# A change to a kernel

A Trainium2 kernel in raw Bass. Each change is traced through the code before it is run; then its result is given, and at the end why.

## The inputs

From the reference program:

~~~python
D_MODEL = 1024
BATCH = 1
SEQ = 128
DEPTH = 2
DEC_BATCH = 1
DEC_SEQ = 128
PAST_LEN = 128
GRID_W = 64
N_LAYERS_A = (DEPTH + 1) // 2
N_LAYERS_B = DEPTH // 2
A_HEADS = 8
A_DQK = 128
A_DV = 256
A_QK = A_HEADS * A_DQK
A_VW = A_HEADS * A_DV
A_IN_COLS = 2 * A_QK + 2 * A_VW + 4 * A_HEADS
A_CONV = 5
A_CHUNK = 64
B_CONV = 31
D_FF = 3584
N_EXPERTS = 8
TOP_K = 2
EPS = 1e-6
POS_THETA = 10000.0
kernel_name = 'hybrid_mlstm_conformer_diffusion_step'
_drawn_inputs = setup_inputs
def setup_inputs(seed: int = 0) -> dict:
    key = jax.random.key(seed)
    ks = jax.random.split(key, 32)
    nrm = lambda k, shape, s: jax.random.normal(k, shape, jnp.float32) * s
    gain = lambda k, shape: 1.0 + nrm(k, shape, 0.02)
    D = D_MODEL
    return {
        'x_prompt': nrm(ks[0], (BATCH, SEQ, D), 1.0),
        'x_sample': nrm(ks[1], (DEC_BATCH, DEC_SEQ, D), 1.0),
        'state_C': nrm(ks[2], (DEC_BATCH, N_LAYERS_A, 2, A_HEADS, A_DQK, A_DV), 0.5),
        'state_n': nrm(ks[3], (DEC_BATCH, N_LAYERS_A, 2, A_HEADS, A_DQK), 0.5),
        'state_m': nrm(ks[4], (DEC_BATCH, N_LAYERS_A, 2, A_HEADS), 1.0),
        'c': nrm(ks[5], (DEC_BATCH, D), 1.0),
        'c_ctx': nrm(ks[6], (D,), 1.0),
        'w_ada': nrm(ks[7], (DEPTH, D, 6 * D), 0.5 * D ** -0.5),
        'b_ada': nrm(ks[8], (DEPTH, 6 * D), 0.02),
        'norm_mix': gain(ks[9], (DEPTH, D)),
        'norm_ffn': gain(ks[10], (DEPTH, D)),
        'a_w_in': nrm(ks[11], (N_LAYERS_A, D, A_IN_COLS), D ** -0.5),
        'a_w_conv': nrm(ks[12], (N_LAYERS_A, A_CONV, 2 * A_QK), A_CONV ** -0.5),
        'a_b_gate': jnp.array([0.0, 3.0, 0.0, 3.0], jnp.float32)[None, :, None]
                    + nrm(ks[13], (N_LAYERS_A, 4, A_HEADS), 0.1),
        'a_gn': gain(ks[14], (N_LAYERS_A, A_VW)),
        'a_w_out': nrm(ks[15], (N_LAYERS_A, A_VW, D), A_VW ** -0.5),
        'b_w_pw1': nrm(ks[16], (N_LAYERS_B, D, 2 * D), D ** -0.5),
        'b_w_dw': nrm(ks[17], (N_LAYERS_B, B_CONV, D), B_CONV ** -0.5),
        'b_b_dw': nrm(ks[18], (N_LAYERS_B, D), 0.02),
        'b_norm': gain(ks[19], (N_LAYERS_B, D)),
        'b_w_pw2': nrm(ks[20], (N_LAYERS_B, D, D), D ** -0.5),
        'ff_w1': nrm(ks[21], (N_LAYERS_A, D, 2 * D_FF), D ** -0.5),
        'ff_w2': nrm(ks[22], (N_LAYERS_A, D_FF, D), D_FF ** -0.5),
        'moe_router': nrm(ks[23], (N_LAYERS_B, D, N_EXPERTS), D ** -0.5),
        'moe_w1': nrm(ks[24], (N_LAYERS_B, N_EXPERTS, D, 2 * D_FF), D ** -0.5),
        'moe_w2': nrm(ks[25], (N_LAYERS_B, N_EXPERTS, D_FF, D), D_FF ** -0.5),
        'norm_out': gain(ks[26], (D,)),
    }
def setup_inputs(seed=0):
    import zlib
    import numpy as np
    out = dict(_drawn_inputs(seed))
    spreads = {}
    factors = {'state_C': 4.525,
     'state_n': 8.0,
     'state_m': 6.698,
     'norm_ffn': 4.118,
     'a_gn': 6.973,
     'b_b_dw': 8.0,
     'b_norm': 6.695,
     'norm_out': 2.791}
    for name, (base, spread) in spreads.items():
        noise = np.random.default_rng([zlib.crc32(name.encode()), seed]).standard_normal(out[name].shape)
        drawn = base * np.exp(spread * noise) if base else spread * noise
        out[name] = __import__('jax').numpy.asarray(drawn.astype(out[name].dtype))
    for name, factor in factors.items():
        out[name] = (out[name] * factor).astype(out[name].dtype)
    return out
~~~

## The kernel

This version passes the check below. Parts that the changes do not touch are left out, as marked.

~~~python
import numpy as np
import concourse.bass as bass
from concourse import mybir
from contextlib import ExitStack
P = 128
D = 1024
KD = D // P
G = 2
T = G * P
HEADS = 8
DV = 256
DVA = DV + 1
# ... lines 13 to 16 left out
A_TAPS, B_TAPS = 5, 31
EPS = 1e-6
WORK = 17040
Q_SCALE = float(P) ** -0.5
ROWS = 32 * (DIR - 1) + HEADS
BIG = 1e30
# ... lines 23 to 34 stand in the diff
ST_FF = ST_OUT + N_OUT
ST_PW1 = ST_FF + FC
N_PW1 = 8
def ada_beside(s):
    return ADA_FIRST + ADA_MID + ADA_LAST * (s + 1) // N_PW1
def pw1_stage(s):
    return ST_PW1 + s + (ada_beside(s - 1) - ADA_FIRST - ADA_MID)
ST_PW2 = ST_PW1 + N_PW1 + ADA_LAST
# ... lines 43 to 67 left out
ITS = G * HEADS
V_ADA = 0
# ... lines 70 to 75 left out
V_BCONV = V_ACONV + A_TAPS * 2 * KD
V_COND = V_BCONV + B_TAPS * KD
V_ALL = V_COND + KD * G
C_ID = 0
# ... lines 80 to 89 left out
def mlstm_conformer_kernel(nc, vecs, consts, rowc, x_in, pos, w_gate, w_router, mix, ff, moe, c0, norm_out,
# ... lines 91 to 96 left out
    with ctx:
        def sb(name, *shape):
            return ctx.enter_context(nc.sbuf_tensor(name, list(shape), f32))
        def sem(name):
            return ctx.enter_context(nc.semaphore(name))
        ring = sb("ring", P, SLOTS, STAGE)
        x = sb("x", P, G, D)
        xn = sb("xn", P, G, D)
        hT = sb("hT", P, KD, T)
        gate_b = sb("gate_b", P, G * D)
        so = sb("so", P, 2 * HEADS, T)
        vec = sb("vec", P, V_ALL)
        cst = sb("cst", P, C_ALL)
# ... lines 110 to 116 stand in the diff
        scl = sb("scl", P, 4, KD, G)
        ss = sb("ss", P, G)
        rstd = sb("rstd", P, G)
        lnv = sb("lnv", P, G)
        small = sb("small", P, 16)
        root = sb("root", P, 4, G)
        f32r = mybir.dt.float32r
        first = ExitStack()
        plan_f = sb("plan_f", P, 8)
        plan = ctx.enter_context(nc.sbuf_tensor("plan", [1, 8], mybir.dt.int32))
        work = first.enter_context(nc.sbuf_tensor("work", [P, WORK], f32))
        at = [0]
        def carve(*shape, rows=P):
            n = int(np.prod(shape))
# ... lines 131 to 153 left out
        shared = at[0]
        tmp = carve(2, DIR, P)
        pe_ = carve(2, DIR, P)
        sT = carve(2, DIR, P)
        at[0] = shared
# ... lines 159 to 165 stand in the diff
        pad31 = carve(KD, G, P + B_TAPS - 1)
        cv = carve(KD, T)
        odd = carve(T)
# ... lines 169 to 172 left out
        assert at[0] <= WORK
        at[0] = 0
# ... lines 175 to 178 left out
        at[0] = 0
# ... lines 180 to 194 left out
        at[0] = 0
# ... lines 196 to 207 left out
        ident = cst[:, C_ID:C_ID + P]
# ... lines 209 to 226 left out
        ps = ctx.enter_context(nc.psum_tensor("ps", [P, 8, 512], f32))
        MODB, MISC, UB, YB, QB = 0, 1, 2, 4, 6
        LAST_BANKS = 0, 1, 7, 6
        vec_in, cst_in, x_in_s, pos_in, late_in = sem("vec_in"), sem("cst_in"), sem("x_in_s"), sem("pos_in"), sem("late_in")
# ... lines 231 to 242 stand in the diff
        memsets = sem("memsets")
        proj_out, conv_done, qk_exp, qk_done, so_ready = (sem("proj_out"), sem("conv_done"), sem("qk_exp"),
                                                          sem("qk_done"), sem("so_ready"))
        front, tmp_ready, p_ready, s_ready, kw_ready = (sem("front"), sem("tmp_ready"), sem("p_ready"),
                                                        sem("s_ready"), sem("kw_ready"))
        num_done, qc_used, num_used, hn_ready = sem("num_done"), sem("qc_used"), sem("num_used"), sem("hn_ready")
        c0_in = [sem("c0_in0"), sem("c0_in1")]
        c_stored = [sem("c_stored0"), sem("c_stored1")]
        m_stored, m_ready, y_stored = sem("m_stored"), sem("m_ready"), sem("y_stored")
        hT_back, og_ready = sem("hT_back"), sem("og_ready")
        gateb_psum, gateb_ready = sem("gateb_psum"), sem("gateb_ready")
        u_done, e_done, act_done = sem("u_done"), sem("e_done"), sem("act_done")
        glu_exp, glu_done, cv_ready, sq_ready, ssq_done = (sem("glu_exp"), sem("glu_done"), sem("cv_ready"),
                                                           sem("sq_ready"), sem("ssq_done"))
        rb_ready, z_ready, ez_ready, zs_ready = sem("rb_ready"), sem("z_ready"), sem("ez_ready"), sem("zs_ready")
        route_psum, route_gap, route_exp = sem("route_psum"), sem("route_gap"), sem("route_exp")
        fin_ready = sem("fin_ready")
        sel_ready, pos_psum, plan_ready = sem("sel_ready"), sem("pos_psum"), sem("plan_ready")
        htok_psum, htok_ready0, htok_ready1 = sem("htok_psum"), sem("htok_ready0"), sem("htok_ready1")
        pick_ready, gathered, picks_used = sem("pick_ready"), sem("gathered"), sem("picks_used")
        hg_hi_ready, hg_ready, back_ready = sem("hg_hi_ready"), sem("hg_ready"), sem("back_ready")
        y_ready, scattered, acc_added = sem("y_ready"), sem("scattered"), sem("acc_added")
        hi_ready, split_ready, front_used = sem("hi_ready"), sem("split_ready"), sem("front_used")
        hT_hi_ready, hT_lo_ready = sem("hT_hi_ready"), sem("hT_lo_ready")
        hid_turned, hid_hi_ready, hid_ready = sem("hid_turned"), sem("hid_hi_ready"), sem("hid_ready")
# ... lines 268 to 270 left out
        def ada_stage(a):
            if a < ADA_FIRST:
                return a
            if a < ADA_FIRST + ADA_MID:
                return ST_ADA + a - ADA_FIRST
            s = next(s for s in range(N_PW1) if a < ada_beside(s))
# ... lines 277 to 282 stand in the diff
                def one(n, row, j):
                    sp.wait_ge(stage_used, n - SLOTS + 1)
                    sp.dma_start(ring[:, slot(base + j), 0:width],
                                 src[bass.ds(row, 1), :, :].rearrange("o p n -> (o p) n")
# ... lines 287 to 296 left out
            sp.dma_start(vec[:, :], vecs).then_inc(vec_in, 16)
# ... lines 298 to 309 left out
            for m in range(SLOTS):
                sp.wait_ge(stage_used, ST_MOE + m - SLOTS + 1)
# ... lines 312 to 318 left out
            with sp.Fori(0, items) as k:
                e = sp.value_load(plan[0:1, bass.ds(k + 1, 1)], min_val=0, max_val=EXPERTS - 1)
                with sp.Fori(0, FC // SLOTS) as i:
                    for j in range(SLOTS):
                        sp.wait_ge(split_ready, k * CUTS + i * (2 * SLOTS)
                                   + (FF_CUTS + (EXPERTS - 1) * CUTS + 2 * (j - SLOTS + 1)))
# ... lines 325 to 330 stand in the diff
            pool.memset(pad[:, :, :, :, P + 2:P + 4], 0.0).then_inc(memsets, 1)
            for h in range(HEADS):
# ... lines 333 to 340 left out
        def _(act):
            n_chain = [0]
            def link(ins):
                n_chain[0] += 1
                ins.then_inc(act_chain, 1)
                act.wait_ge(act_chain, n_chain[0])
            act.wait_ge(vec_in, 16)
            act.activation(ce[:, :], vec[:, V_COND:V_COND + KD * G], ACT.Exp, scale=-1.0).then_inc(cond_exp, 1)
# ... lines 349 to 352 left out
            def square_sum(q):
                act.wait_ge(x_ready, q + 1)
                act.activation(xn[:, 0, :], x[:, 0, :], ACT.Square, accum_out=ss[:, 0:1]).then_inc(ss_ready, 1)
                act.wait_ge(rstd_ready, q + 1)
# ... lines 357 to 366 stand in the diff
                                       scale=scl[:, q, k, 0:1], bias=mod[:, 3 * q, k, 0:1]).then_inc(hT0_ready, 1)
            def gate_copies(q):
                for i in range(4):
                    act.wait_ge(gateb_psum, 4 * q + i + 1)
                    if i == 0:
# ... lines 372 to 379 stand in the diff
                act.activation(rt[:, w, :, :], ps[0:ROWS, MISC, w * T:(w + 1) * T], ACT.Identity,
                               bias=rc[:, w:w + 1]).then_inc(gate_raw, 1)
            act.wait_ge(gate_abs, 1)
            link(act.activation(rt[:, 5, :, :], rt[:, 4, :, :], ACT.Exp))
            act.activation(rt[:, 6, :, :], rt[:, 5, :, :], ACT.Ln, bias=cst[0:ROWS, C_ONE:C_ONE + 1]).then_inc(gate_ln, 1)
            act.wait_ge(gate_M, 1)
            act.activation(row[:, 2:4, :], rt[:, 4, :, :], ACT.Exp, scale=-1.0).then_inc(gate_exps, 1)
            act.activation(row[:, 4, :], row[:, 7, :], ACT.Exp, scale=-1.0, bias=rc[:, 2:3]).then_inc(gate_exps, 1)
            act.activation(row[:, 5, :], row[:, 0, :], ACT.Exp, bias=small[0:ROWS, 0:1]).then_inc(gate_exps, 1)
            def silu_exp(s):
# ... lines 390 to 392 left out
                act.activation(eq[:, s % 2, :, :], ca[:, s % 2, :, :], ACT.Tanh, scale=0.5).then_inc(qk_exp, 1)
            for s in range(N_IN):
                b = UB + s % 2
                act.wait_ge(stage_used, ST_IN + s + 1)
                if s < HEADS:
# ... lines 398 to 402 left out
                    act.activation(pad[:, s % 2, 1, :, 2:P + 2], ps[:, b, T:2 * T].rearrange("p (g t) -> p g t", g=G),
                                   ACT.Copy).then_inc(proj_out, 1)
                elif s < 2 * HEADS:
                    act.activation(vaug[:, :, s - HEADS, 0:DV], ps[:, b, :].rearrange("p (g v) -> p g v", g=G),
                                   ACT.Copy).then_inc(proj_out, 1)
                else:
                    i = 2 * (s - 2 * HEADS)
                    act.activation(so[:, i:i + 2, :], ps[:, b, :].rearrange("p (c t) -> p c t", c=2), ACT.Tanh,
                                   scale=0.5).then_inc(proj_out, 1)
                if 1 <= s <= HEADS:
                    silu_exp(s - 1)
            def decay_scores(it):
                h, g = it // 2, it % 2
                act.wait_ge(tmp_ready, it + 1)
                if it == 0:
                    act.wait_ge(cols_ready, 1)
                for d in range(DIR):
                    r = 32 * d + h
                    ins = act.activation(pe_[:, it % 2, d, :], tmp[:, it % 2, d, :], ACT.Exp, scale=-1.0,
                                         bias=col[:, g, r:r + 1])
                ins.then_inc(p_ready, 1)
            decay_scores(0)
            for it in range(ITS):
# ... lines 426 to 429 left out
                if g == 0:
                    if h >= 2:
                        act.wait_ge(c_stored[h % 2], 16 * (h // 2))
                    act.activation(stc[:, h % 2, :, :], ps[:, QB:QB + 2, 0:DVA], ACT.Copy).then_inc(qc_used, 1)
                    act.wait_ge(qc_used, it + 1)
                    act.dma_start(c_out[h], stc[:, h % 2, :, :]).then_inc(c_stored[h % 2], 16)
                else:
                    if it >= 2:
                        act.wait_ge(num_used, it)
                    for d in range(DIR):
                        r = 32 * d + h
                        ins = act.activation(qcs[:, d, :], ps[:, QB + d, 0:DVA], ACT.Copy, scale=kscale[:, 0, r:r + 1])
                    ins.then_inc(qc_used, 1)
# ... lines 443 to 448 stand in the diff
            def ff_high(c, j):
                n = ST_FF + c
                act.wait_ge(loaded[slot(n)], 16 * (n // SLOTS + 1))
                if c >= 2:
                    if j == 0:
                        act.wait_ge(front_used, c - 1)
                    else:
                        act.wait_ge(stage_used, ST_FF + c - 1)
                act.activation(w_hi[:, (2 * c + j) % W_BUFS, :], ring[:, slot(n), j * CUT * ROW:(j + 1) * CUT * ROW],
                               ACT.Copy).then_inc(hi_ready, 1)
            act.wait_ge(stage_used, ST_OUT + 1)
# ... lines 460 to 463 left out
            norm_turn(1)
            for b in range(2):
                ks = slice(4 * b, 4 * b + 4)
                act.wait_ge(hT0_ready, 8 + 4 * b + 4)
                act.wait_ge(hT1_ready, 8 + 4 * b + 4)
                act.activation(hT_hi[:, ks, :], hT[:, ks, :], ACT.Copy).then_inc(hT_hi_ready, 1)
            gate_copies(1)
            for c in range(FC):
                for j in range(2):
                    if c + 1 < FC:
                        ff_high(c + 1, j)
                    if j == 0:
                        act.wait_ge(u_done, c + 1)
# ... lines 477 to 483 stand in the diff
                if s >= 1:
                    act.wait_ge(cv_ready, s)
# ... lines 486 to 491 stand in the diff
            act.wait_ge(ssq_done, N_PW1)
            link(act.activation(rb, ps[:, YB, 0:T], ACT.Ln, scale=1.0 / D, bias=eps))
            act.activation(rb, rb, ACT.Exp, scale=-0.5).then_inc(rb_ready, 1)
            for k in range(KD):
                act.wait_ge(z_ready, k + 1)
                act.activation(ez[:, k, :], z[:, k, :], ACT.Tanh, scale=0.5).then_inc(ez_ready, 1)
            norm_turn(3)
            gate_copies(3)
            act.wait_ge(route_gap, 1)
            act.activation(tk[:, 3, :], tk[:, 2, :], ACT.Exp).then_inc(route_exp, 1)
            for b in range(2):
                act.wait_ge(htok_psum, b + 1)
                act.activation(htok[:, 0, b * 512:(b + 1) * 512], ps[:, YB + b, :], ACT.Copy).then_inc(htok_ready0, 1)
            def hg_high(i):
                act.wait_ge(gathered, i + 1)
                act.activation(hg_hi, ps[:, UB:UB + 2, :].rearrange("p b (k t) -> p (b k) t", k=4), ACT.Copy
                               ).then_inc(hg_hi_ready, 1)
            def last_output(i):
                act.wait_ge(stage_used, i * CUTS + ST_MOE)
                act.activation(y_sb.rearrange("p (b n) -> p b n", b=2), ps[:, YB:YB + 2, :], ACT.Copy
# ... lines 512 to 515 left out
            with act.Fori(0, items) as i:
                for s in range(CUTS + 1):
# ... lines 518 to 523 left out
                    for q in range(GROUPS):
                        if s == behind(UP_END[q]):
                            act.wait_ge(u_done, i * GROUPS + (FC + q + 1))
                            act.activation(th, ps[:, 2 * (q % 2), :], ACT.Tanh, scale=0.5).then_inc(e_done, 1)
                        if s == behind(TURN_ROW[q]):
                            act.wait_ge(hid_turned, i * GROUPS + (q + 1))
                            act.activation(hid_hi[:, q % 2, :], ps[:, 6, :], ACT.Copy).then_inc(hid_hi_ready, 1)
                    if s == behind(GATHER_ROW):
                        hg_high(i + 1)
                    if s < CUTS:
# ... lines 534 to 536 left out
                        act.wait_ge(stage_used, i * CUTS + (ST_MOE + s - W_BUFS + 1))
                        act.activation(w_hi[:, s % W_BUFS, :], ring[:, sl, s % 2 * CUT * ROW:(s % 2 + 1) * CUT * ROW],
                                       ACT.Copy).then_inc(hi_ready, 1)
# ... lines 540 to 543 left out
            act.activation(xn[:, 0, :], x[:, 0, :], ACT.Copy, scale=rstd[:, 0:1]).then_inc(xn0_ready, 1)
            act.wait_ge(fin_ready, 1)
            act.dma_start(y_out[:, 1, :], xn[:, 1, :]).then_inc(y_stored, 16)
            act.wait_ge(fin_ready, 2)
            act.dma_start(y_out[:, 0, :], xn[:, 0, :]).then_inc(y_stored, 16)
# ... lines 549 to 553 left out
        def _(dve):
            n_chain = [0]
            def link(ins):
                n_chain[0] = n_chain[0] + 1
                ins.then_inc(dve_chain, 1)
                dve.wait_ge(dve_chain, n_chain[0])
            STT, TT, TS = dve.scalar_tensor_tensor, dve.tensor_tensor, dve.tensor_scalar
            def rsqrt(out, total, n, width, last=None):
# ... lines 562 to 566 left out
                for step in range(3):
                    link(TT(t, y, y, ALU.mult))
                    link(STT(t, t, -0.5, v, ALU.mult, ALU.mult))
                    end = STT(out if step == 2 else y, t, 1.5, y, ALU.add, ALU.mult)
                    if step < 2:
                        link(end)
                return end
# ... lines 574 to 599 stand in the diff
                dve.wait_ge(ss_ready, q + 1)
                rsqrt(rstd[:, :], ss[:, :], D, G).then_inc(rstd_ready, 1)
                dve.wait_ge(rstd_ready, q + 1)
            def norm(q):
                dve.wait_ge(x_ready, q + 1)
                square_sum(q)
                TS(xn[:, 1, :], x[:, 1, :], rstd[:, 1:2], None, ALU.mult).then_inc(xn1_ready, 1)
            def norm_turn(q):
                if q > 0:
                    norm(q)
# ... lines 610 to 623 stand in the diff
                dve.tensor_copy(rt[0:32, 2 + w, :, :], rt[0:32, w, :, :])
                link(dve.tensor_copy(rt[32:ROWS, 2 + w, :, :], rt[32:ROWS, w, :, ::-1]))
            STT(rt[:, 4, :, :], rt[:, 3, :, :], -1.0, rt[:, 3, :, :], ALU.mult, ALU.min).then_inc(gate_abs, 1)
            dve.wait_ge(gate_ln, 1)
            link(STT(rt[:, 7, :, :], rt[:, 3, :, :], 0.0, rt[:, 6, :, :], ALU.min, ALU.subtract))
# ... lines 629 to 631 left out
            link(TT(row[:, 0:2, :], rt[:, 2, :, :], rt[:, 3, :, :], ALU.subtract))
# ... lines 633 to 635 left out
            TT(rt[:, 4, :, :], rt[:, 3, :, :], row[:, 6:8, :], ALU.add).then_inc(gate_M, 1)
# ... lines 637 to 641 left out
            def conv_qk(s):
# ... lines 643 to 645 left out
                for t in range(A_TAPS):
                    for j in range(2):
                        w = vec[:, V_ACONV + t * 2 * KD + 2 * s + j:V_ACONV + t * 2 * KD + 2 * s + j + 1]
                        out = ca[:, s % 2, j, :].rearrange("p (g t) -> p g t", g=G)
                        src = pad[:, s % 2, j, :, t:t + P]
# ... lines 651 to 667 left out
            TS(kscale[:, 0, :], kscale[:, 0, :], Q_SCALE, None, ALU.mult).then_inc(cols_ready, 1)
# ... lines 669 to 672 left out
            def masked(it):
                dve.wait_ge(front, it + 1)
                TT(tmp[:, it % 2, :, :], ps[:, UB + it % 2, P:3 * P].rearrange("p (d t) -> p d t", d=DIR), mask,
                   ALU.add).then_inc(tmp_ready, 1)
            def out_gate(it):
                h, g = it // 2, it % 2
                dve.wait_ge(hT_back, it + 1)
                for c in range(2):
                    f = 2 * h + c
                    o = so[:, f, g * P:(g + 1) * P]
                    ins = STT(o, ps[:, UB + it % 2, c * P:(c + 1) * P], vec[:, V_GN + f:V_GN + f + 1], o,
                              ALU.mult, ALU.mult)
# ... lines 685 to 691 stand in the diff
                dve.wait_ge(p_ready, it + 1)
                if it >= 2:
# ... lines 694 to 696 left out
                for d in range(DIR):
                    ins = STT(sT[:, it % 2, d, :], pe_[:, it % 2, d, :], 0.25 * Q_SCALE, ps[:, b, 0:P], ALU.mult,
                              ALU.mult)
                ins.then_inc(s_ready, 1)
                if g == 0:
# ... lines 702 to 704 left out
                        r = 32 * d + h
                        ins = TS(kw[:, d, :], ps[:, b, 3 * P:4 * P], kscale[:, 1, r:r + 1], None, ALU.mult)
# ... lines 707 to 715 stand in the diff
                if g == 0:
                    src = ps[:, YB:YB + 2, :]
                    link(dve.tensor_copy(small[:, 8:10].unsqueeze(2), src[:, :, DV:DVA]))
                    den = small[:, 8:10]
                else:
                    src = nm
                    dve.wait_ge(qc_used, it + 1)
                    link(TT(nm, ps[:, YB:YB + 2, 0:DVA], qcs, ALU.add))
                    link(dve.tensor_copy(small[:, 8:10].unsqueeze(2), nm[:, :, DV:DVA]))
                    den = small[:, 8:10]
                link(STT(small[:, 10:12], den, -1.0, den, ALU.mult, ALU.max))
                link(TT(small[:, 12:14], small[:, 10:12], col[:, 2 + g, h:h + 33:32], ALU.max))
                link(dve.reciprocal(small[:, 14:16], small[:, 12:14]))
                link(TS(h0, src[:, 0, 0:DV], small[:, 14:15], None, ALU.mult))
                if it >= 1:
                    dve.wait_ge(hn_ready, it)
                STT(hs, src[:, 1, 0:DV], small[:, 15:16], h0, ALU.mult, ALU.add).then_inc(num_used, 1)
                dve.wait_ge(hs_squared, it + 1)
                link(rsqrt(small[:, 6:7], small[:, 4:5], DV, 1))
                if it >= 1:
# ... lines 736 to 744 stand in the diff
                gv = gate_b[:, 0:G * D].rearrange("p (b n) -> p b n", b=4)
                for b in range(4):
                    ins = STT(gv[:, b, :], gv[:, b, :], scale, ps[:, YB + b, :], ALU.mult, ALU.mult)
                link(ins)
                TT(x[:, :, :], x[:, :, :], gate, ALU.add).then_inc(x_ready, 1)
            def ff_low(c, j):
                n = 2 * c + j
                dve.wait_ge(hi_ready, n + 1)
                TT(w_lo[:, n % W_BUFS, :], ring[:, slot(ST_FF + c), j * CUT * ROW:(j + 1) * CUT * ROW],
# ... lines 754 to 757 left out
            norm_turn(1)
            for b in range(2):
                ks = slice(4 * b, 4 * b + 4)
                dve.wait_ge(hT_hi_ready, b + 1)
                TT(hT_lo[b], hT[:, ks, :], hT_hi[:, ks, :].bitcast(f32), ALU.subtract).then_inc(hT_lo_ready, 1)
# ... lines 763 to 777 left out
            for s in range(N_PW1):
# ... lines 779 to 786 left out
                for t in range(B_TAPS):
                    w = vec[:, V_BCONV + t * KD + s:V_BCONV + t * KD + s + 1]
                    src, to = pad31[:, s, :, t:t + P], even_odd[t % 2]
                    if t == 0:
                        ins = TS(to, src, w, vec[:, V_BDW + s:V_BDW + s + 1], ALU.mult, ALU.add)
                    elif t == 1:
                        ins = TS(to, src, w, None, ALU.mult)
                    else:
                        dve.wait_ge(dve_chain, begun + t - 1)
                        ins = STT(to, src, w, to, ALU.mult, ALU.add)
                    ins.then_inc(dve_chain, 1)
# ... lines 798 to 806 stand in the diff
                    STT(z[:, k, :], cv[:, k, :], vec[:, V_BNORM + k:V_BNORM + k + 1], rb, ALU.mult, ALU.mult
                        ).then_inc(z_ready, 1)
                if k >= 2:
                    dve.wait_ge(ez_ready, k - 1)
                    STT(z[:, k - 2, :], ez[:, k - 2, :], 1.0, z[:, k - 2, :], ALU.add, ALU.mult
                        ).then_inc(zs_ready, 1)
            residual(2, ST_PW2 + N_PW2, 0.5)
            norm_turn(3)
            def bc(a):
                return a.unsqueeze(2).to_broadcast([P, G, EXPERTS])
            dve.wait_ge(route_psum, 1)
            link(dve.tensor_copy(lg, ps[:, MISC, 0:G * EXPERTS].rearrange("p (g e) -> p g e", g=G)))
# ... lines 819 to 828 left out
            TT(sel, oh[:, 0, :, :], oh[:, 1, :, :], ALU.add).then_inc(sel_ready, 1)
            TT(tk[:, 2, :], tk[:, 1, :], tk[:, 0, :], ALU.subtract).then_inc(route_gap, 1)
# ... lines 831 to 884 left out
            def add_output(i, n):
# ... lines 886 to 888 left out
                TT(a, ps[:, 7, :], a, ALU.add).then_inc(acc_added, 1)
# ... lines 890 to 893 left out
            with dve.Fori(0, items) as i:
                for s in range(CUTS + 1):
# ... lines 896 to 902 left out
                    for q in range(GROUPS):
                        b = 2 * (q % 2)
                        if s == behind(UP_END[q]):
# ... lines 906 to 908 left out
                            STT(hid_tok, sg, 0.5, ps[:, b + 1, :], ALU.mult, ALU.mult).then_inc(act_done, 1)
# ... lines 910 to 921 left out
            dve.wait_ge(gateb_ready, 16)
            link(TT(acc, acc, gate, ALU.mult))
            link(TT(x[:, :, :], x[:, :, :], acc, ALU.add))
            for n in range(5):
# ... lines 926 to 934 left out
                before = part_n
# ... lines 936 to 939 left out
            square_sum(4)
            no = gain_out
            STT(xn[:, 1, :], x[:, 1, :], rstd[:, 1:2], no, ALU.mult, ALU.mult).then_inc(fin_ready, 1)
            dve.wait_ge(xn0_ready, 5)
            TT(xn[:, 0, :], xn[:, 0, :], no, ALU.mult).then_inc(fin_ready, 1)
        @block.tensor
        def _(pe):
            def arrived(n, j=None):
                j = n if j is None else j
                sl = slot(j)
                turn = n // SLOTS if isinstance(n, int) else None
                assert turn is not None
                pe.wait_ge(loaded[sl], 16 * (turn + 1))
# ... lines 953 to 970 stand in the diff
                        for i in range(4):
                            k = 4 * b + i
# ... lines 973 to 978 stand in the diff
                return f[:, k, g * P:(g + 1) * P]
            pe.wait_ge(cond_ready, 1)
# ... lines 981 to 987 stand in the diff
                    ins = pe.matmul(ps[0:ROWS, MISC, w * T:(w + 1) * T], wg[:, k, w, :], hT[:, k, :],
                                    start=(k == 0), stop=(k == KD - 1))
            ins.then_inc(gates_psum, 1)
            for s in range(N_IN):
# ... lines 992 to 1004 left out
                ins.then_inc(stage_used, 1)
# ... lines 1006 to 1034 left out
            for it in range(ITS):
# ... lines 1036 to 1048 left out
                        pe.matmul(ps[:, QB + d, 0:DVA], tokens(qkT, h, 1), c0b[:, h % 2, d, :], start=True, stop=True)
                for d in range(DIR):
                    ins = pe.matmul(ps[:, YB + d, 0:DVA], sT[:, it % 2, d, :], vaug[:, g, h, :], start=True, stop=True)
# ... lines 1052 to 1066 stand in the diff
                        ins = pe.matmul(ps[:, i, c * P:(c + 1) * P],
                                        mod[:, v, k, i // 2:i // 2 + 1].to_broadcast([P, P]), ident,
                                        start=True, stop=True)
                    ins.then_inc(gateb_psum, 1)
            def down(src, base, stages, src_ready=None):
                for s in range(stages):
                    w = arrived(base + s)
                    for kk in range(2):
                        k = 2 * s + kk
                        if src_ready is not None:
                            pe.wait_ge(src_ready, k + 1)
                        for g in range(G):
                            for hf in range(2):
                                ins = pe.matmul(ps[:, YB + 2 * g + hf, :], tokens(src, k, g),
                                                w[:, kk * D + hf * 512:kk * D + (hf + 1) * 512],
                                                start=(k == 0), stop=(k == 2 * stages - 1))
                    ins.then_inc(stage_used, 1)
            pe.wait_ge(og_ready, ITS)
            gate_rows(0)
            pe.wait_ge(num_used, ITS)
            pe.wait_ge(qc_used, ITS)
            pe.wait_ge(gateb_ready, 4)
# ... lines 1089 to 1091 left out
            pe.wait_ge(gateb_ready, 8)
# ... lines 1093 to 1111 left out
            def down_part(c):
                b = (2 * c + 1) % W_BUFS
                pe.wait_ge(act_done, c + 1)
                for g in range(G):
                    for hf in range(2):
                        w = slice(ROW + hf * 512, ROW + (hf + 1) * 512)
                        t = slice(g * P, (g + 1) * P)
                        ins = three(ps[:, YB + 2 * g + hf, :], ff_hi[:, c % 2, t], ff_lo[:, c % 2, t], w_hi[:, b, w],
                                    w_lo[:, b, w], c == 0, c == FC - 1)
                ins.then_inc(stage_used, 1)
            pe.wait_ge(hT_lo_ready, 2)
            up_part(0)
            for c in range(1, FC):
# ... lines 1125 to 1133 stand in the diff
                          ).then_inc(ssq_done, 1)
            for s in range(N_PW1):
                w = arrived(pw1_stage(s))
                if s >= 2:
                    pe.wait_ge(glu_done, s - 1)
                for j in range(2):
                    for k in range(KD):
# ... lines 1141 to 1153 stand in the diff
            pe.wait_ge(gateb_ready, 14)
            for g in range(G):
                for k in range(KD):
                    ins = pe.matmul(ps[:, MISC, g * EXPERTS:(g + 1) * EXPERTS], tokens(hT, k, g), wr[:, k, :],
                                    start=(k == 0), stop=(k == KD - 1))
            ins.then_inc(route_psum, 1)
            pe.wait_ge(gateb_ready, 16)
            for g in range(G):
                for b in range(2):
                    for i in range(4):
                        ins = pe.transpose(ps[:, YB + 2 * g + b, i * P:(i + 1) * P], tokens(hT, 4 * b + i, g), ident)
                    ins.then_inc(htok_psum, 1)
            pe.wait_ge(sel_ready, 1)
            for g in range(G):
                pe.matmul(ps[:, MISC, g * EXPERTS:(g + 1) * EXPERTS], tri, sel[:, g, :], start=True, stop=(g == 0))
# ... lines 1169 to 1196 left out
            with pe.Fori(0, items) as i:
                pe.wait_ge(hg_ready, i + 1)
                for r, (kind, q, k, half) in enumerate(EXPERT_ROWS):
# ... lines 1200 to 1214 left out
                    if r % CUT == CUT - 1:
                        ins.then_inc(stage_used, 1)
# ... lines 1217 to 1261 left out
def kernel(**inputs):
# ... lines 1263 to 1265 left out
    def chunks(v):
# ... lines 1267 to 1272 left out
    rowc = np.zeros((ROWS, 4), np.float32)
    w_gate = np.zeros((P, KD, 2, ROWS), np.float32)
    gw = a["a_w_in"][0][:, 6144:].reshape(KD, P, 4, HEADS).transpose(1, 0, 2, 3)
# ... lines 1276 to 1281 left out
    def columns(w, width):
        n = w.shape[1] // width
        return w.reshape(KD, P, n, width).transpose(2, 1, 0, 3).reshape(n, P, KD * width)
# ... lines 1285 to 1291 stand in the diff
    mix = np.concatenate([ada[:ADA_FIRST], columns(a["a_w_in"][0][:, :6144], 256),
                          ada[ADA_FIRST:ADA_FIRST + ADA_MID], rows_of(a["a_w_out"][0], 2), *beside,
                          rows_of(a["b_w_pw2"][0], 2)])
    def swiglu(w1, w2):
        return np.concatenate([columns(w1[:, :FF], P), columns(w1[:, FF:], P), rows_of(w2, 1)], axis=2)
    ff = swiglu(a["ff_w1"][0], a["ff_w2"][0])
    moe = np.empty((EXPERTS, FC, P, PER, ROW), np.float32)
    for e in range(EXPERTS):
        w1 = a["moe_w1"][0, e].reshape(KD, P, 2, GROUPS, ROW)
        w2 = a["moe_w2"][0, e].reshape(GROUPS, GC, P, 2, ROW)
        for r, (kind, q, k, half) in enumerate(EXPERT_ROWS):
            moe[e, r // PER, :, r % PER] = w2[q, k, :, half] if kind == "down" else w1[k, :, int(kind == "up"), q]
    moe = moe.reshape(EXPERTS * FC, P, STAGE)
    c0 = np.concatenate([a["state_C"][0, 0], a["state_n"][0, 0][..., None]], axis=-1).transpose(1, 2, 0, 3)
# ... lines 1306 to 1322 left out
~~~

## The check

Each version is built for the chip and then run in the instruction-level simulator with its race detector on. The run must end, and the outputs must be finite and agree with the reference within bounds. A version can fail by a data race, a semaphore race, a deadlock, NaN or inf, wrong values, a read of memory that it has not written, or a refusal by the build. The simulator fills memory that was never written with NaN and refuses most reads of bytes that still belong to an earlier tile. The race detector takes semaphore waits and drains, with what follows from them, as order. Queue order serves between TensorE's matmuls and transposes, except in the row-tile case below; on another engine it does not order a compute instruction's write after an earlier compute instruction's read, whatever the distance. It also counts as data races, when nothing orders them, two engines on one PSUM bank and 32-partition quadrant, reads included; two matmuls from different row tiles of one tiling mode into one bank and quadrant; and two Pool instructions in which different Q7 cores both read or both write the same 16 partitions, the cores being counted from each operand's start partition. A wait on an engine's compute instruction covers its earlier compute instructions. Most reads of SBUF or PSUM bytes last written under another tensor's name are refused, padding included.

## Change 1, to the kernel above

~~~diff
--- before.py
+++ after.py
@@ -23,12 +23,15 @@
 SLOTS = 7
 STAGE = 3072
 MIX = 2048
-ADA_STAGES = 2 * 6 * D // 256
-ADA_FIRST = 8
+ADA_TILES = 4
+ADA_COLS = 512
+ADA_WIDE = ADA_TILES * ADA_COLS
+ADA_STAGES = 2 * 6 * D // ADA_WIDE * KD
+ADA_FIRST = KD
 ST_IN = ADA_FIRST
 N_IN = 24
 ST_ADA = ST_IN + N_IN
-ADA_LAST = 3 * 4
+ADA_LAST = 2 * KD
 ADA_MID = ADA_STAGES - ADA_FIRST - ADA_LAST
 ST_OUT = ST_ADA + ADA_MID
 N_OUT = 8
@@ -110,7 +113,7 @@
         rc = sb("rc", ROWS, 4)
         wg = so[:, :, :].rearrange("p c t -> p (c t)")[:, 0:KD * 2 * ROWS].rearrange("p (k w r) -> p k w r", k=KD, w=2)
         wr = sb("wr", P, KD, EXPERTS)
-        silu_c = sb("silu_c", P, KD * G)
+        silu_c = sb("silu_c", P, KD, 32)
         ce = sb("ce", P, KD * G)
         cd = sb("cd", P, KD * G)
         mod = sb("mod", P, 12, KD, G)
@@ -159,7 +162,8 @@
         ca = carve(2, 2, T)
         eq = carve(2, 2, T)
         rt = xn[0:ROWS, :, :].rearrange("p g d -> p (g d)").rearrange("p (n g t) -> p n g t", g=G, t=P)
-        pad = gate_b[:, 0:2 * 2 * G * (P + A_TAPS - 1)].rearrange("p (b j g t) -> p b j g t", b=2, j=2, g=G)
+        ada_rows = gate_b[:, 0:ADA_COLS]
+        pad = gate_b[:, ADA_COLS:ADA_COLS + 2 * 2 * G * (P + A_TAPS - 1)].rearrange("p (b j g t) -> p b j g t", b=2, j=2, g=G)
         at[0] = 0
         fe = carve(2, T)
         fd = carve(T)
@@ -231,12 +235,12 @@
         no_in = sem("no_in")
         loaded = [sem(f"loaded{i}") for i in range(SLOTS)]
         stage_used = sem("stage_used")
-        cond_exp, cond_ready = sem("cond_exp"), sem("cond_ready")
+        cond_exp, cond_ready, silu_zero = sem("cond_exp"), sem("cond_ready"), sem("silu_zero")
         dve_chain, act_chain = sem("dve_chain"), sem("act_chain")
         x_ready, ss_ready, rstd_ready, hs_squared = sem("x_ready"), sem("ss_ready"), sem("rstd_ready"), sem("hs_squared")
         xn0_ready, xn1_ready, turned = sem("xn0_ready"), sem("xn1_ready"), sem("turned")
         hT0_ready, hT1_ready = sem("hT0_ready"), sem("hT1_ready")
-        mod_ready = sem("mod_ready")
+        mod_ready, ada_out, ada_turned = sem("mod_ready"), sem("ada_out"), sem("ada_turned")
         gates_psum, gate_raw, gate_abs, gate_ln = sem("gates_psum"), sem("gate_raw"), sem("gate_abs"), sem("gate_ln")
         gate_M, gate_exps, nat_ready, cols_psum, cols_ready = (sem("gate_M"), sem("gate_exps"), sem("nat_ready"),
                                                                sem("cols_psum"), sem("cols_ready"))
@@ -277,6 +281,8 @@
             return pw1_stage(s) + 1 + a - ada_beside(s - 1)
         def ada_through(it):
             return ADA_FIRST + ADA_MID * (it + 1) // ITS
+        def wide_done(before, after):
+            return [a // KD - 1 for a in range(before + 1, after + 1) if a % KD == 0]
         @block.sync
         def _(sp):
             def load(src, base, count, width, first=0):
@@ -325,6 +331,7 @@
                         expert_stage(None, e * FC + i * SLOTS + j, j)
         @block.gpsimd
         def _(pool):
+            pool.memset(silu_c[:, :, :], 0.0).then_inc(silu_zero, 1)
             pool.memset(vaug[:, :, :, DV:DVA], 1.0).then_inc(memsets, 1)
             pool.wait_ge(x_ready, 1)
             pool.memset(pad[:, :, :, :, 0:2], 0.0).then_inc(memsets, 1)
@@ -357,10 +364,12 @@
             def norm_turn(q):
                 square_sum(q)
                 act.activation(xn[:, 0, :], x[:, 0, :], ACT.Copy, scale=rstd[:, 0:1]).then_inc(xn0_ready, 1)
+                turn_out(q)
+            def turn_out(q):
                 for b in range(2):
                     act.wait_ge(turned, 4 * q + b + 1)
                     if b == 0:
-                        act.wait_ge(mod_ready, 2 * (3 * q + 2))
+                        act.wait_ge(mod_ready, (3 * q + 1) // 2 + 1)
                     for i in range(4):
                         k = 4 * b + i
                         act.activation(hT[:, k, 0:P], ps[:, YB + b, i * P:(i + 1) * P], ACT.Identity,
@@ -372,8 +381,16 @@
                         act.wait_ge(x_ready, q + 1)
                     act.activation(gate[:, i // 2, (i % 2) * 512:(i % 2 + 1) * 512], ps[:, i, :],
                                    ACT.Copy).then_inc(gateb_ready, 1)
+            def ada_evict(w, stage):
+                act.wait_ge(stage_used, stage + 1)
+                if w >= 1:
+                    act.wait_ge(ada_turned, w)
+                act.activation(ada_rows, ps[:, MODB, :], ACT.Copy).then_inc(ada_out, 1)
             act.wait_ge(cst_in, 16)
-            norm_turn(0)
+            square_sum(0)
+            act.activation(xn[:, 0, :], x[:, 0, :], ACT.Copy, scale=rstd[:, 0:1]).then_inc(xn0_ready, 1)
+            ada_evict(0, ada_stage(ADA_FIRST - 1))
+            turn_out(0)
             act.wait_ge(late_in, 48)
             act.wait_ge(gates_psum, 1)
             for w in range(2):
@@ -443,6 +460,8 @@
                 act.wait_ge(num_used, it + 1)
                 act.activation(hsq, hs, ACT.Square, accum_out=small[:, 4:5]).then_inc(hs_squared, 1)
                 act.wait_ge(hs_squared, it + 1)
+                for w in wide_done(ada_through(it - 1) if it else ADA_FIRST, ada_through(it)):
+                    ada_evict(w, ada_stage(w * KD + KD - 1))
             act.wait_ge(m_ready, 1)
             act.dma_start(m_out, small[0:ROWS, 1:2]).then_inc(m_stored, 16)
             gate_copies(0)
@@ -477,7 +496,6 @@
                         act.activation(ff_th[:, c % 2, :], ps[:, UB + c % 2, 0:T], ACT.Tanh, scale=0.5
                                        ).then_inc(e_done, 1)
             norm_turn(2)
-            gate_copies(2)
             for s in range(N_PW1):
                 act.wait_ge(stage_used, pw1_stage(s) + 1)
                 act.activation(fe[:, s % 2, :], ps[:, UB + s % 2, T:2 * T], ACT.Tanh, scale=0.5).then_inc(glu_exp, 1)
@@ -486,6 +504,9 @@
                     if s >= 3:
                         act.wait_ge(ssq_done, s - 2)
                     act.activation(sqb[:, (s - 1) % 2, :], cv[:, s - 1, :], ACT.Square).then_inc(sq_ready, 1)
+                for w in wide_done(ada_beside(s - 1), ada_beside(s)):
+                    ada_evict(w, ada_stage(w * KD + KD - 1))
+            gate_copies(2)
             act.wait_ge(cv_ready, N_PW1)
             act.wait_ge(ssq_done, N_PW1 - 2)
             act.activation(sqb[:, (N_PW1 - 1) % 2, :], cv[:, N_PW1 - 1, :], ACT.Square).then_inc(sq_ready, 1)
@@ -574,26 +595,29 @@
             dve.wait_ge(cond_exp, 1)
             link(TS(cd[:, :], ce[:, :], 1.0, None, ALU.add))
             link(dve.reciprocal(ce[:, :], cd[:, :]))
-            TT(silu_c[:, :], vec[:, V_COND:V_COND + KD * G], ce[:, :], ALU.mult).then_inc(cond_ready, 1)
+            dve.wait_ge(silu_zero, 1)
+            TT(silu_c[:, :, 0:G], vec[:, V_COND:V_COND + KD * G].rearrange("p (k g) -> p k g", g=G),
+               ce[:, :].rearrange("p (k g) -> p k g", g=G), ALU.mult).then_inc(cond_ready, 1)
             dve.wait_ge(x_in_s, 16)
             dve.wait_ge(pos_in, 16)
             TT(x[:, 1, :], x[:, 1, :], gate[:, 1, :], ALU.add).then_inc(x_ready, 1)
-            def modulation(hv):
-                v, half = hv // 2, (hv % 2) * KD // 2
-                ks = slice(half, half + KD // 2)
-                def spread(at):
-                    return vec[:, at + half:at + half + KD // 2].unsqueeze(2).to_broadcast([P, KD // 2, G])
-                dve.wait_ge(stage_used, ada_stage(2 * hv + 1) + 1)
-                bias = spread(V_ADA + v * KD)
-                src = ps[:, MODB + hv % 2, :].rearrange("p (k g r) -> p k g r", k=KD // 2, g=G)[:, :, :, 0]
-                if v % 3 == 1:
+            def modulation(w):
+                dve.wait_ge(ada_turned, w + 1)
+                chunks = slice(w * 2 * KD, (w + 1) * 2 * KD)
+                src = ps[:, MISC, :].rearrange("p (c j r) -> p c j r", c=4, j=ADA_TILES)[:, :, :, 0:G]
+                bias = vec[:, V_ADA + w * 2 * KD:V_ADA + (w + 1) * 2 * KD].rearrange("p (j c) -> p c j", c=4)
+                out = mod[:, :, :, :].rearrange("p v k g -> p (v k) g")[:, chunks, :]
+                ins = TT(out.rearrange("p (j c) g -> p c j g", c=4), src,
+                         bias.unsqueeze(3).to_broadcast([P, 4, ADA_TILES, G]), ALU.add)
+                v = next((v for v in (2 * w, 2 * w + 1) if v % 3 == 1), None)
+                if v is None:
+                    ins.then_inc(mod_ready, 1)
+                else:
+                    link(ins)
                     q = v // 3
-                    link(TT(mod[:, v, ks, :], src, bias, ALU.add))
                     gain = V_NMIX + (q // 2) * KD if q % 2 == 0 else V_NFFN + (q // 2) * KD
-                    STT(scl[:, q, ks, :], mod[:, v, ks, :], 1.0, spread(gain), ALU.add, ALU.mult
-                        ).then_inc(mod_ready, 1)
-                else:
-                    TT(mod[:, v, ks, :], src, bias, ALU.add).then_inc(mod_ready, 1)
+                    STT(scl[:, q, :, :], mod[:, v, :, :], 1.0, vec[:, gain:gain + KD].unsqueeze(2).to_broadcast([P, KD, G]),
+                        ALU.add, ALU.mult).then_inc(mod_ready, 1)
             def square_sum(q):
                 link(dve.tensor_tensor_reduce(out=xn[:, 1, :], in0=x[:, 1, :], in1=x[:, 1, :], scale=1.0, scalar=0.0,
                                               op0=ALU.mult, op1=ALU.add, accum_out=ss[:, 1:2]))
@@ -610,14 +634,13 @@
                 for b in range(2):
                     dve.wait_ge(turned, 4 * q + b + 3)
                     if q == 0 and b == 0:
-                        dve.wait_ge(mod_ready, 4)
+                        dve.wait_ge(mod_ready, 1)
                     for i in range(4):
                         k = 4 * b + i
                         TS(hT[:, k, P:T], ps[:, YB + 2 + b, i * P:(i + 1) * P], scl[:, q, k, 1:2], mod[:, 3 * q, k, 1:2],
                            ALU.mult, ALU.add).then_inc(hT1_ready, 1)
             norm(0)
-            for hv in range(ADA_FIRST // 2):
-                modulation(hv)
+            modulation(0)
             norm_turn(0)
             dve.wait_ge(gate_raw, 2)
             for w in range(2):
@@ -685,7 +708,6 @@
                 ins.then_inc(og_ready, 1)
             dve.wait_ge(so_ready, HEADS)
             masked(0)
-            made = ADA_FIRST // 2
             for it in range(ITS):
                 h, g = it // 2, it % 2
                 b = UB + it % 2
@@ -707,9 +729,9 @@
                     ins.then_inc(kw_ready, 1)
                 if it >= 1:
                     out_gate(it - 1)
-                    while 2 * (made + 1) <= ada_through(it - 1):
-                        modulation(made)
-                        made += 1
+                if it >= 2:
+                    for w in wide_done(ada_through(it - 3) if it > 2 else ADA_FIRST, ada_through(it - 2)):
+                        modulation(w)
                 if it + 1 < ITS:
                     masked(it + 1)
                 dve.wait_ge(num_done, it + 1)
@@ -736,9 +758,8 @@
                     dve.wait_ge(hT_back, it)
                 TS(hn, hs, small[:, 6:7], None, ALU.mult).then_inc(hn_ready, 1)
             out_gate(ITS - 1)
-            while 2 * (made + 1) <= ADA_FIRST + ADA_MID:
-                modulation(made)
-                made += 1
+            for w in wide_done(ada_through(ITS - 3), ADA_FIRST + ADA_MID):
+                modulation(w)
             def residual(q, last_stage, scale=1.0):
                 dve.wait_ge(stage_used, last_stage)
                 dve.wait_ge(gateb_ready, 4 * q + 4)
@@ -798,9 +819,11 @@
                 n_chain[0] = begun + B_TAPS
                 dve.wait_ge(dve_chain, n_chain[0])
                 TT(out, out, even_odd[1], ALU.add).then_inc(cv_ready, 1)
-                while 2 * (made + 1) <= ada_beside(s):
-                    modulation(made)
-                    made += 1
+                if s >= 1:
+                    for w in wide_done(ada_beside(s - 2), ada_beside(s - 1)):
+                        modulation(w)
+            for w in wide_done(ada_beside(N_PW1 - 2), ADA_STAGES):
+                modulation(w)
             dve.wait_ge(rb_ready, 1)
             for k in range(KD + 2):
                 if k < KD:
@@ -953,18 +976,26 @@
                 return ring[:, sl, :]
             def ada(a, n):
                 w = arrived(n)
-                hv = a // 2
-                if a % 2 == 0 and hv >= 2:
-                    pe.wait_ge(mod_ready, hv - 1)
-                    if hv == ADA_FIRST // 2 + 1:
-                        pe.wait_ge(cols_ready, 1)
-                for j in range(2):
-                    c = (2 * (a % 2) + j) * P
-                    for k in range(KD):
-                        ins = pe.matmul(ps[:, MODB + hv % 2, c:c + P], w[:, k * 256 + j * P:k * 256 + (j + 1) * P],
-                                        silu_c[:, k * G:(k + 1) * G].unsqueeze(2).to_broadcast([P, G, P // G]), start=(k == 0), stop=(k == KD - 1))
+                k = a % KD
+                if k == 0 and a >= KD:
+                    pe.wait_ge(ada_out, a // KD)
+                for j in range(ADA_TILES):
+                    ins = pe.matmul(ps[32 * j:32 * j + 32, MODB, :], silu_c[:, k, :],
+                                    w[:, j * ADA_COLS:(j + 1) * ADA_COLS], start=(k == 0), stop=(k == KD - 1))
                 ins.then_inc(stage_used, 1)
+            def ada_turn(w):
+                pe.wait_ge(ada_out, w + 1)
+                if w == 1:
+                    pe.wait_ge(cols_ready, 1)
+                if w >= 2:
+                    pe.wait_ge(mod_ready, w)
+                for c in range(4):
+                    ins = pe.transpose(ps[:, MISC, c * P:(c + 1) * P], ada_rows[:, c * P:(c + 1) * P], ident)
+                ins.then_inc(ada_turned, 1)
             def norm_turn(q):
+                turn(q)
+                turned_out(q)
+            def turn(q):
                 for g in range(G):
                     pe.wait_ge([xn0_ready, xn1_ready][g], q + 1)
                     for b in range(2):
@@ -973,6 +1004,7 @@
                             ins = pe.transpose(ps[:, YB + 2 * g + b, i * P:(i + 1) * P], xn[:, g, k * P:(k + 1) * P],
                                                ident)
                         ins.then_inc(turned, 1)
+            def turned_out(q):
                 pe.wait_ge(hT0_ready, 8 * q + 8)
                 pe.wait_ge(hT1_ready, 8 * q + 8)
             def tokens(f, k, g):
@@ -981,7 +1013,9 @@
             for a in range(ADA_FIRST):
                 ada(a, ada_stage(a))
             pe.wait_ge(cst_in, 16)
-            norm_turn(0)
+            turn(0)
+            ada_turn(0)
+            turned_out(0)
             pe.wait_ge(late_in, 48)
             for w in range(2):
                 for k in range(KD):
@@ -1052,15 +1086,22 @@
                 ins.then_inc(num_done, 1)
                 if it + 1 < ITS:
                     front_step(it + 1)
+                if it >= 1:
+                    for w in wide_done(ada_through(it - 2) if it > 1 else ADA_FIRST, ada_through(it - 1)):
+                        ada_turn(w)
                 while a < ada_through(it):
                     ada(a, ada_stage(a))
                     a += 1
                 turn_head(it)
+            for w in wide_done(ada_through(ITS - 2), ADA_FIRST + ADA_MID):
+                ada_turn(w)
             def gate_rows(q):
                 v = 3 * q + 2
-                pe.wait_ge(mod_ready, 2 * (v + 1))
+                pe.wait_ge(mod_ready, v // 2 + 1)
                 if q == 0:
-                    pe.wait_ge(mod_ready, (ADA_FIRST + ADA_MID) // 2)
+                    pe.wait_ge(mod_ready, (ADA_FIRST + ADA_MID) // KD)
+                if q == 2:
+                    pe.wait_ge(mod_ready, ADA_STAGES // KD)
                 for i in range(4):
                     for c in range(4):
                         k = 4 * (i % 2) + c
@@ -1125,9 +1166,7 @@
                 up_part(c)
                 down_part(c - 1)
             down_part(FC - 1)
-            gate_rows(2)
             norm_turn(2)
-            pe.wait_ge(gateb_ready, 12)
             def square_sum(s):
                 pe.wait_ge(sq_ready, s + 1)
                 pe.matmul(ps[:, YB, 0:T], ones, sqb[:, s % 2, :], start=(s == 0), stop=(s == N_PW1 - 1)
@@ -1141,13 +1180,20 @@
                         ins = pe.matmul(ps[:, UB + s % 2, j * T:(j + 1) * T], w[:, (j * KD + k) * P:(j * KD + k + 1) * P],
                                         hT[:, k, :], start=(k == 0), stop=(k == KD - 1))
                 ins.then_inc(stage_used, 1)
+                if s >= 1:
+                    for w in wide_done(ada_beside(s - 2), ada_beside(s - 1)):
+                        ada_turn(w)
                 while a < ada_beside(s):
                     ada(a, ada_stage(a))
                     a += 1
                 if s >= 2:
                     square_sum(s - 2)
+            for w in wide_done(ada_beside(N_PW1 - 2), ADA_STAGES):
+                ada_turn(w)
             square_sum(N_PW1 - 2)
             square_sum(N_PW1 - 1)
+            gate_rows(2)
+            pe.wait_ge(gateb_ready, 12)
             down(z, ST_PW2, N_PW2, zs_ready)
             gate_rows(3)
             norm_turn(3)
@@ -1285,7 +1331,7 @@
     def rows_of(w, per):
         n = w.shape[0] // P // per
         return w.reshape(n, per, P, D).transpose(0, 2, 1, 3).reshape(n, P, per * D)
-    ada = np.concatenate([columns(a["w_ada"][0], 256), columns(a["w_ada"][1], 256)])
+    ada = a["w_ada"].reshape(2, KD, P, 3, ADA_WIDE).transpose(0, 3, 1, 2, 4).reshape(ADA_STAGES, P, ADA_WIDE)
     pw1 = a["b_w_pw1"][0]
     pw1 = np.concatenate([columns(pw1[:, :D], P), columns(pw1[:, D:], P)], axis=2)
     beside = [part for s in range(N_PW1) for part in (pw1[s:s + 1], ada[ada_beside(s - 1):ada_beside(s)])]
~~~

### Trace

1. The diff, in order:
   - Constants: `ADA_TILES = 4`, `ADA_COLS = 512`, `ADA_WIDE = 2048`, `ADA_STAGES = 2*6*1024//2048*8 = 48`, `ADA_FIRST = 8`, `ADA_LAST = 16`, `ADA_MID = 24`.
   - `silu_c` grows to [P, 8, 32]. `ada_rows` takes `gate_b[:, 0:512]` and `pad` moves to columns 512 to 1567.
   - New semaphores: `silu_zero`, `ada_out`, `ada_turned`. New helper: `wide_done`.
   - Pool zeroes `silu_c`.
   - ACT: `turn_out` is split off, `ada_evict` copies bank MODB into `ada_rows`, `mod_ready` thresholds change, and `gate_copies(2)` moves behind the pw1 loop.
   - DVE: `silu_c` is written strided, `modulation(w)` reads bank MISC, and its call places change.
   - PE: `ada` uses four 32-row outputs, `ada_turn` is new, and `gate_rows(2)` moves behind the last `square_sum`.
   - Host: `ada` is laid out as [wide tile, k].

2. Stage counts. The old split was 8, 28, 12; the new one is 8, 24, 16. Both total 48, so ST_PW2 and what follows keep their numbers. Each stage is still 2048 wide, so the ring row fits. `silu_c` adds 240 words, 960 bytes. The named tensors ring, x, xn, hT, gate_b, so and work come to 50,832 words, 203,328 bytes. The widths of `cst` and `vec` are partly left out, so the total cannot be formed. The growth is small.

3. Does `ada` write legal and complete data? `ps[32 * j:32 * j + 32, MODB, :]` with j = 0..3 starts at 0, 32, 64, 96, with 512 fp32 columns, exactly one bank. The Trainium skill's PSUM page says a first matmul clears bits only for the quadrants it writes, so four groups in separate quadrants of one bank stay independent over k = 0..7. K is 128 for all, so there is one row tile. All 128 rows are written, because `silu_c[:, k, :]` has 32 columns, and the 30 padding columns of `silu_c` are zero: Pool's memset raises `silu_zero`, DVE waits on it, then raises `cond_ready`, which PE waits on.

4. Index check. Wide column n = 512j + 128c + r lands at row 32j + g. After the transpose it is partition r, MISC column 128c + 32j + g. The view "(c j r)" with 0:G picks it, and the output chunk "(j c)" is 4j + c, which is n // 128. The bias is split the same way. Three free dims per operand fit the 3-D patterns of the skill's tensor-tensor layout. The host transpose gives a = 8w + k. The values agree.

5. `mod_ready` now counts wide tiles. Scale vector v = 3q+1 needs tile v//2: q = 0, 1, 2, 3 gives thresholds 1, 3, 4, 6. Gate v = 3q+2 gives 2, 3, 5, 6. `scl` is made at w = 0, 2, 3, 5 for q = 0, 1, 2, 3. These match.

6. First trip. PE runs stages 0 to 7, then `turn(0)`, then waits `ada_out >= 1`. ACT raises it after `stage_used >= 8`, before `turn_out(0)`. PE's `ada_turn(0)` frees DVE's `modulation(0)`, which raises `mod_ready` to 1 for both turn halves. The gates overwrite MISC only after `hT0_ready` and `hT1_ready` reach 8, both behind that read. There is no cycle and no race here.

7. Is `ada_rows` clear of other `gate_b` content? The position add reads `gate[:, 1, :]`, and the eviction follows `x_ready >= 1`. `pad` starts at 512, so the conv phase is disjoint. `gate_copies(0)` overwrites `ada_rows` only after `gateb_psum`, issued by PE behind `ada_turn(3)`. Tile 4 is evicted after `square_sum(2)` waited `x_ready >= 3`, behind the residual that reads the gate. This closes.

8. Heads loop. `ada_through` is 17 at it = 5, 24 at it = 10, 32 at it = 15.
   - Evictions of w = 1, 2, 3 fall at ACT it = 5, 10, 15.
   - Turns fall at PE it = 6, 11 and behind the loop.
   - Modulations fall at DVE it = 7, 12 and behind the loop.

   `ada(16)` at PE it = 5 waits `ada_out >= 2`. ACT's eviction there needs `num_used >= 6` and stage a = 15. PE issues `num_done`, `front_step(6)` and stage 15 before the wait, and `hn` of it = 5 needs only `hT_back >= 5`. So it proceeds. MISC reuse is held by `cols_ready` at w = 1 and `mod_ready >= w` afterwards.

9. Beside pw1, `ada_beside(s)` = 34 + 2s, so tile 4 completes at s = 3 and tile 5 at s = 7. ACT evicts 4 at s = 3 after `cv_ready >= 3` and `ssq_done >= 1`. PE's `square_sum(0)` at s = 2 supplies the latter. PE turns tile 4 at s = 4 and then waits `ada_out >= 5` for a = 40. DVE modulates it at the end of s = 4. All of these advance.

10. End of pw1: can the moved gate work meet its partner? ACT's loop issues the Square of `cv[:, s - 1, :]` for s = 1..7, so `sq_ready` stands at 7 after the loop. At s = 7 it also evicts tile 5. The next ACT statement is `gate_copies(2)`, whose first line is `act.wait_ge(gateb_psum, 4 * q + i + 1)`, that is 9. Only behind it comes the Square of `cv[:, N_PW1 - 1, :]` with the eighth `sq_ready`.

11. PE after its loop: `ada_turn(5)` passes with `ada_out` 6. `square_sum(N_PW1 - 2)` waits `sq_ready >= 7` and passes. `square_sum(N_PW1 - 1)` starts with `pe.wait_ge(sq_ready, s + 1)`, that is 8. Only behind it stands `gate_rows(2)`, which raises `gateb_psum` from 8 to 9.

12. Is there another source for either count? `gateb_psum` is raised only inside `gate_rows`: calls 0 and 1 give 8, and call 3 comes later still. `sq_ready` gets its eighth increment only from that one ACT instruction. ACT waits for 9 behind PE's wait for 8, and PE's 8 lies behind ACT's wait for 9. The old order escaped this because `gate_rows(2)` and `gate_copies(2)` both came before pw1. DVE then also stops at `rb_ready`, after modulating tile 5.

13. Weighing. Layout, thresholds, bank reuse and the first five tiles' handshakes hold. The cycle between ACT and PE on `gateb_psum` 9 and `sq_ready` 8 occurs on every schedule, with no earlier fault found. The run should stop after the pw1 loop and never finish.

Verdict before the run: it deadlocks (chance of passing: 2 in 100).

### Result

The version deadlocked.

~~~text
DeadlockException: Deadlock detected!
simulate(): machine quiescent with 21 timeline(s) still parked — deadlock:
  core 0 I-1154: parked on SemWait { wait: SyncWait { sync_type: semaphore, id: 164, ant_name: Some("gateb_psum"), wait_mode: sem_ge_imm, wait_value: Some(9), wait_reg: None }, receive_overhead_ns: 4 }
  core 0 I-305: parked on SemWait { wait: SyncWait { sync_type: semaphore, id: 113, ant_name: Some("stage_used"), wait_mode: sem_ge_imm, wait_value: Some(117), wait_reg: None }, receive_overhead_ns: 0 }
  core 0 I-3629: parked on SemWait { wait: SyncWait { sync_type: semaphore, id: 174, ant_name: Some("rb_ready"), wait_mode: sem_ge_imm, wait_value: Some(1), wait_reg: None }, receive_overhead_ns: 7 }
[cut]
~~~

## Trying a fix

Steps 10 to 12 found this fault: ACT is parked on `gateb_psum` 9, DVE on `rb_ready` 1, and `stage_used` 117 is the sync queue's wait for the first `down` stage. PE's `sq_ready` 8 line is presumably in the cut part. ACT must issue its last Square before `gate_copies(2)`.

~~~diff
--- before.py
+++ after.py
@@ -507,8 +507,8 @@
                 for w in wide_done(ada_beside(s - 1), ada_beside(s)):
                     ada_evict(w, ada_stage(w * KD + KD - 1))
-            gate_copies(2)
             act.wait_ge(cv_ready, N_PW1)
             act.wait_ge(ssq_done, N_PW1 - 2)
             act.activation(sqb[:, (N_PW1 - 1) % 2, :], cv[:, N_PW1 - 1, :], ACT.Square).then_inc(sq_ready, 1)
+            gate_copies(2)
             act.wait_ge(ssq_done, N_PW1)
             link(act.activation(rb, ps[:, YB, 0:T], ACT.Ln, scale=1.0 / D, bias=eps))
~~~

The eighth `sq_ready` now needs only `cv_ready` 8 and `ssq_done` 6, so PE reaches `gate_rows(2)` and feeds the copies. `mod_ready` 6 covers the readers of banks 0 to 3, and the sums stay in bank 4, which the gate rows leave alone. No count or space changes. The remaining risk is a value or race fault in code behind the stall that the first run never reached; it weighs little. Chance of passing: 87 in 100.

The patched version passed the check.

The run confirms that the patch cures the fault; the patched version was not run on a chip. The bank claim rests partly on left-out lines. "ACT must issue its last Square before `gate_copies(2)`" is too strong: PE's `gate_rows(2)` could instead stand before `square_sum(N_PW1 - 1)`. That order was not run.

## Why change 1 failed

The deciding rule: each engine issues its own queue in order, and a semaphore wait holds everything behind it. Before the change, `gate_rows(2)` and `gate_copies(2)` both preceded pw1, so on ACT every `sq_ready` increment, and on PE every wait for one, stood behind the pair. A chip would hang too.

The trace in hindsight. The forecast of a deadlock was right, and steps 10 to 12 decided it. Step 2 left the space total open because the widths of `cst` and `vec` are not printed; the build was reached and run, so that doubt is settled. The patched version passed, so the check found no second fault behind the stall.

To carry over. When a pair of matching calls on two engines is moved past a software-pipelined loop, list each engine's tail after the loop in order, and check that no increment, the last drained item's first of all, stands behind the moved call that waits on one engine while its wait stands before the partner call that feeds it on the other.
